# Layer-norm statistics reworked: direct broadcast mean, per-token variance columns and a diagonal matmul for the reciprocal deviation

A Trainium2 kernel in Tile, reviewed for correctness before it was run.

## The reference

~~~python
import math
import jax, jax.numpy as jnp
from jax import lax
import numpy as np
D_MODEL = 1024
BATCH = 1
SEQ = 256
DEPTH = 2
GRID_W = 64
CTX_LEN = 256
MIX_W = D_MODEL // 2
N_BRANCH = 4
CHUNK = 128
GMLP_GROUPS = 4
GMLP_GD = MIX_W // GMLP_GROUPS
CONV_W = 31
MLSTM_HEADS = 4
MLSTM_DH = MIX_W // MLSTM_HEADS
QK_CONV = 3
POOL_WINDOWS = (2, 4, 8, 16)
POOL_GD = MIX_W // len(POOL_WINDOWS)
D_FF = 128 * ((8 * D_MODEL // 3 + 127) // 128)
ALPHA = (2 * DEPTH) ** 0.25
BETA = (8 * DEPTH) ** -0.25
LN_EPS = 1e-6
FFN_RES = 0.5
OFF_A = 0
OFF_B = OFF_A + 2 * MIX_W
OFF_C = OFF_B + 2 * MIX_W
OFF_C_GATES = OFF_C + 3 * MIX_W
OFF_C_O = OFF_C_GATES + 4 * MLSTM_HEADS
OFF_D = OFF_C_O + MIX_W
OFF_G = OFF_D + MIX_W
IN_COLS = OFF_G + N_BRANCH * D_MODEL
kernel_name = "hybrid_gated_branch_dit_trunk"
def _norm_f32(x):
    xf = x.astype(jnp.float32)
    mu = jnp.mean(xf, axis=-1, keepdims=True)
    var = jnp.mean(jnp.square(xf - mu), axis=-1, keepdims=True)
    return (xf - mu) * lax.rsqrt(var + LN_EPS)
def layer_norm(x, g, b):
    return (_norm_f32(x) * g + b).astype(x.dtype)
def modulate(h, mods, s):
    return h * (1 + mods[..., s, 1, :]) + mods[..., s, 0, :]
def residual(h, y, mods, s, g, b, r):
    return layer_norm(ALPHA * h + r * mods[..., s, 2, :] * y, g, b)
def pos_emb_2d(rows):
    quarter = D_MODEL // 4
    t = jnp.arange(rows * GRID_W)
    r = (t // GRID_W).astype(jnp.float32)
    col = (t % GRID_W).astype(jnp.float32)
    freqs = jnp.exp(-math.log(10000.0) * jnp.arange(quarter, dtype=jnp.float32) / quarter)
    er = r[:, None] * freqs
    ec = col[:, None] * freqs
    return jnp.concatenate([jnp.sin(er), jnp.cos(er), jnp.sin(ec), jnp.cos(ec)], axis=-1)
def swiglu_ffn(h, w_in, w_out):
    a = h @ w_in
    return (jax.nn.silu(a[..., :D_FF]) * a[..., D_FF:]) @ w_out
def depthwise_conv(x, w):
    k = w.shape[0]
    return lax.conv_general_dilated(
        x, w[:, None, :], window_strides=(1,), padding=[(k // 2, k - 1 - k // 2)],
        dimension_numbers=('NWC', 'WIO', 'NWC'), feature_group_count=x.shape[-1])
def gmlp_mixer(p, ln_g, ln_b, ws, bs):
    B, N, _ = p.shape
    a = jax.nn.gelu(p)
    u, v = a[..., :MIX_W], a[..., MIX_W:]
    v = layer_norm(v, ln_g, ln_b).reshape(B, N // CHUNK, CHUNK, GMLP_GROUPS, GMLP_GD)
    z = jnp.einsum('gts,bcsgd->bctgd', ws, v) + bs.T[:, :, None]
    return u * z.reshape(B, N, MIX_W)
def conv_module(p, w, b, ln_g, ln_b):
    a = p[..., :MIX_W] * jax.nn.sigmoid(p[..., MIX_W:])
    a = depthwise_conv(a, w) + b
    return jax.nn.silu(layer_norm(a, ln_g, ln_b))
def _heads(t):
    B, N, _ = t.shape
    return t.astype(jnp.float32).reshape(B, N, MLSTM_HEADS, MLSTM_DH).transpose(0, 2, 1, 3)
def _gates(pg):
    g = pg.astype(jnp.float32).reshape(pg.shape[0], pg.shape[1], 4, MLSTM_HEADS).transpose(2, 0, 3, 1)
    return g[0], jax.nn.log_sigmoid(g[1]), g[2], jax.nn.log_sigmoid(g[3])
def _chunked(t):
    B, H, N = t.shape[:3]
    return jnp.moveaxis(t.reshape((B, H, N // CHUNK, CHUNK) + t.shape[3:]), 2, 0)
def _unchunk(t):
    t = jnp.moveaxis(t, 0, 2)
    return t.reshape(t.shape[:2] + (t.shape[2] * t.shape[3],) + t.shape[4:])
def _flip(t):
    return jnp.flip(t, axis=2)
def zero_state(b):
    return (jnp.zeros((b, MLSTM_HEADS, MLSTM_DH, MLSTM_DH), jnp.float32),
            jnp.zeros((b, MLSTM_HEADS, MLSTM_DH), jnp.float32),
            jnp.zeros((b, MLSTM_HEADS), jnp.float32))
def _state_update(state, k, v, li, b):
    C, n, m = state
    b_end = b[..., -1]
    logw = b_end[..., None] - b + li
    m_new = jnp.maximum(b_end + m, jnp.max(logw, axis=-1))
    w = jnp.exp(logw - m_new[..., None])
    decay = jnp.exp(b_end + m - m_new)
    C_new = decay[..., None, None] * C + jnp.einsum('bhs,bhsv,bhsk->bhvk', w, v, k)
    n_new = decay[..., None] * n + jnp.einsum('bhs,bhsk->bhk', w, k)
    return (C_new, n_new, m_new)
def _chunk_step(state, xs):
    q, k, v, li, lf = xs
    C, n, m = state
    b = jnp.cumsum(lf, axis=-1)
    seen = jnp.tril(jnp.ones((CHUNK, CHUNK), dtype=bool))
    d = jnp.where(seen, b[..., :, None] - b[..., None, :] + li[..., None, :], -jnp.inf)
    inter = b + m[..., None]
    m_t = jnp.maximum(inter, jnp.max(d, axis=-1))
    s = jnp.einsum('bhtk,bhsk->bhts', q, k) * jnp.exp(d - m_t[..., None])
    w_inter = jnp.exp(inter - m_t)
    num = jnp.einsum('bhts,bhsv->bhtv', s, v) + w_inter[..., None] * jnp.einsum('bhvk,bhtk->bhtv', C, q)
    den = jnp.sum(s, axis=-1) + w_inter * jnp.einsum('bhk,bhtk->bht', n, q)
    h = num / jnp.maximum(jnp.abs(den), jnp.exp(-m_t))[..., None]
    return _state_update(state, k, v, li, b), h
def _state_step(state, xs):
    k, v, li, lf = xs
    return _state_update(state, k, v, li, jnp.cumsum(lf, axis=-1)), None
def mlstm_scan(q, k, v, li, lf, state):
    state, h = lax.scan(_chunk_step, state, tuple(_chunked(t) for t in (q, k, v, li, lf)))
    return _unchunk(h), state
def mlstm_final_state(k, v, li, lf, state):
    state, _ = lax.scan(_state_step, state, tuple(_chunked(t) for t in (k, v, li, lf)))
    return state
def _mlstm_k(pk, w_k):
    return _heads(jax.nn.silu(depthwise_conv(pk, w_k))) * MLSTM_DH ** -0.5
def mlstm_mixer(pc, qk_conv_w, ln_g, st_f, st_b):
    B, N, _ = pc.shape
    q = _heads(jax.nn.silu(depthwise_conv(pc[..., :MIX_W], qk_conv_w[:, :MIX_W])))
    k = _mlstm_k(pc[..., MIX_W:2 * MIX_W], qk_conv_w[:, MIX_W:])
    v = _heads(pc[..., 2 * MIX_W:3 * MIX_W])
    li_f, lf_f, li_b, lf_b = _gates(pc[..., 3 * MIX_W:3 * MIX_W + 4 * MLSTM_HEADS])
    o = pc[..., 3 * MIX_W + 4 * MLSTM_HEADS:]
    h_f, st_f = mlstm_scan(q, k, v, li_f, lf_f, st_f)
    h_b, st_b = mlstm_scan(_flip(q), _flip(k), _flip(v), _flip(li_b), _flip(lf_b), st_b)
    h = _norm_f32(h_f + _flip(h_b)).transpose(0, 2, 1, 3).reshape(B, N, MIX_W)
    return jax.nn.sigmoid(o) * (h * ln_g).astype(pc.dtype), st_f, st_b
def mlstm_context_states(h_ctx, w_kvg, b_kvg, w_k):
    pc = h_ctx @ w_kvg + b_kvg
    k = _mlstm_k(pc[..., :MIX_W], w_k)
    v = _heads(pc[..., MIX_W:2 * MIX_W])
    li_f, lf_f, li_b, lf_b = _gates(pc[..., 2 * MIX_W:])
    st0 = zero_state(h_ctx.shape[0])
    return (mlstm_final_state(k, v, li_f, lf_f, st0),
            mlstm_final_state(_flip(k), _flip(v), _flip(li_b), _flip(lf_b), st0))
def pool_mixer(p, w, scale):
    B, N, _ = p.shape
    pf = p.astype(jnp.float32)
    cs = jnp.concatenate([jnp.zeros((B, 1, MIX_W), jnp.float32), jnp.cumsum(pf, axis=1)], axis=1)
    t = jnp.arange(N)
    outs = []
    for g, win in enumerate(POOL_WINDOWS):
        lo, hi = win // 2, win - 1 - win // 2
        start = jnp.clip(t - lo, 0, N)
        stop = jnp.clip(t + hi + 1, 0, N)
        sl = slice(g * POOL_GD, (g + 1) * POOL_GD)
        mean = (cs[:, stop, sl] - cs[:, start, sl]) / (stop - start).astype(jnp.float32)[:, None]
        outs.append(mean - pf[..., sl])
    d = jnp.stack(outs, axis=2)
    y = jnp.einsum('bngd,gde->bnge', d, w.astype(jnp.float32)).reshape(B, N, MIX_W)
    return (y * scale).astype(p.dtype)
def gated_merge(branches, pg, w_branch, w_out):
    B, N, _ = pg.shape
    ys = jnp.stack(branches, axis=2)
    proj = jnp.einsum('bnim,imd->bnid', ys, w_branch)
    gate = jax.nn.sigmoid(pg.reshape(B, N, N_BRANCH, D_MODEL))
    return jnp.sum(gate * proj, axis=2) @ w_out
def token_mixer(h, lw, st_f, st_b):
    p = h @ lw['w_in'] + lw['b_in']
    y_a = gmlp_mixer(p[..., OFF_A:OFF_B], lw['gmlp_ln_g'], lw['gmlp_ln_b'], lw['gmlp_ws'], lw['gmlp_bs'])
    y_b = conv_module(p[..., OFF_B:OFF_C], lw['conv_w'], lw['conv_b'], lw['conv_ln_g'], lw['conv_ln_b'])
    y_c, st_f, st_b = mlstm_mixer(p[..., OFF_C:OFF_D], lw['qk_conv_w'], lw['mlstm_ln_g'], st_f, st_b)
    y_d = pool_mixer(p[..., OFF_D:OFF_G], lw['pool_w'], lw['pool_scale'])
    y = gated_merge([y_a, y_b, y_c, y_d], p[..., OFF_G:], lw['w_branch'], lw['w_out'])
    return y, st_f, st_b
def setup_inputs(seed: int = 0) -> dict:
    key = jax.random.key(seed)
    ks = jax.random.split(key, 32)
    def nrm(k, shape, s):
        return jax.random.normal(k, shape, jnp.float32) * s
    d = D_MODEL
    b_in = nrm(ks[11], (DEPTH, IN_COLS), 0.02)
    f_bias = jnp.linspace(3.0, 6.0, MLSTM_HEADS, dtype=jnp.float32) + nrm(ks[12], (DEPTH, 2, MLSTM_HEADS), 0.1)
    fo = OFF_C_GATES
    b_in = b_in.at[:, fo + MLSTM_HEADS:fo + 2 * MLSTM_HEADS].set(f_bias[:, 0])
    b_in = b_in.at[:, fo + 3 * MLSTM_HEADS:fo + 4 * MLSTM_HEADS].set(f_bias[:, 1])
    return {
        'x': nrm(ks[0], (BATCH, SEQ, d), 1.0),
        'c': nrm(ks[1], (BATCH, d), 1.0),
        'ctx': nrm(ks[2], (BATCH, CTX_LEN, d), 1.0),
        'c_ctx': nrm(ks[3], (d,), 1.0),
        'w_ada': nrm(ks[4], (DEPTH, d, 9 * d), 0.5 * d ** -0.5),
        'b_ada': nrm(ks[5], (DEPTH, 9 * d), 0.02),
        'ln_g': 1.0 + nrm(ks[6], (DEPTH, 3, d), 0.05),
        'ln_b': nrm(ks[7], (DEPTH, 3, d), 0.02),
        'ffn_w_in': nrm(ks[8], (DEPTH, 2, d, 2 * D_FF), d ** -0.5),
        'ffn_w_out': nrm(ks[9], (DEPTH, 2, D_FF, d), BETA * D_FF ** -0.5),
        'w_in': nrm(ks[10], (DEPTH, d, IN_COLS), d ** -0.5),
        'b_in': b_in,
        'gmlp_ln_g': 1.0 + nrm(ks[13], (DEPTH, MIX_W), 0.05),
        'gmlp_ln_b': nrm(ks[14], (DEPTH, MIX_W), 0.02),
        'gmlp_ws': nrm(ks[15], (DEPTH, GMLP_GROUPS, CHUNK, CHUNK), CHUNK ** -0.5),
        'gmlp_bs': 1.0 + nrm(ks[16], (DEPTH, GMLP_GROUPS, CHUNK), 0.05),
        'conv_w': nrm(ks[17], (DEPTH, CONV_W, MIX_W), CONV_W ** -0.5),
        'conv_b': nrm(ks[18], (DEPTH, MIX_W), 0.02),
        'conv_ln_g': 1.0 + nrm(ks[19], (DEPTH, MIX_W), 0.05),
        'conv_ln_b': nrm(ks[20], (DEPTH, MIX_W), 0.02),
        'qk_conv_w': nrm(ks[21], (DEPTH, QK_CONV, 2 * MIX_W), QK_CONV ** -0.5),
        'mlstm_ln_g': 1.0 + nrm(ks[22], (DEPTH, MIX_W), 0.05),
        'pool_w': nrm(ks[23], (DEPTH, len(POOL_WINDOWS), POOL_GD, POOL_GD), POOL_GD ** -0.5),
        'pool_scale': 1.0 + nrm(ks[24], (DEPTH, MIX_W), 0.05),
        'w_branch': nrm(ks[25], (DEPTH, N_BRANCH, MIX_W, d), MIX_W ** -0.5),
        'w_out': nrm(ks[26], (DEPTH, d, d), BETA * d ** -0.5),
    }
def reference(x, c, ctx, c_ctx, w_ada, b_ada, ln_g, ln_b, ffn_w_in, ffn_w_out, w_in, b_in,
              gmlp_ln_g, gmlp_ln_b, gmlp_ws, gmlp_bs, conv_w, conv_b, conv_ln_g, conv_ln_b,
              qk_conv_w, mlstm_ln_g, pool_w, pool_scale, w_branch, w_out):
    n_lat = x.shape[1]
    rows = n_lat // GRID_W
    x = x + pos_emb_2d(rows).astype(x.dtype)[None]
    h_ctx = ctx
    for l in range(DEPTH):
        last = l == DEPTH - 1
        lw = {'w_in': w_in[l], 'b_in': b_in[l], 'gmlp_ln_g': gmlp_ln_g[l], 'gmlp_ln_b': gmlp_ln_b[l],
              'gmlp_ws': gmlp_ws[l], 'gmlp_bs': gmlp_bs[l], 'conv_w': conv_w[l], 'conv_b': conv_b[l],
              'conv_ln_g': conv_ln_g[l], 'conv_ln_b': conv_ln_b[l], 'qk_conv_w': qk_conv_w[l],
              'mlstm_ln_g': mlstm_ln_g[l], 'pool_w': pool_w[l], 'pool_scale': pool_scale[l],
              'w_branch': w_branch[l], 'w_out': w_out[l]}
        mod_x = (jax.nn.silu(c) @ w_ada[l] + b_ada[l]).reshape(c.shape[0], 1, 3, 3, D_MODEL)
        mod_c = (jax.nn.silu(c_ctx) @ w_ada[l] + b_ada[l]).reshape(3, 3, D_MODEL)
        x = residual(x, swiglu_ffn(modulate(x, mod_x, 0), ffn_w_in[l, 0], ffn_w_out[l, 0]),
                     mod_x, 0, ln_g[l, 0], ln_b[l, 0], FFN_RES)
        h_ctx = residual(h_ctx, swiglu_ffn(modulate(h_ctx, mod_c, 0), ffn_w_in[l, 0], ffn_w_out[l, 0]),
                         mod_c, 0, ln_g[l, 0], ln_b[l, 0], FFN_RES)
        cm = modulate(h_ctx, mod_c, 1)
        if last:
            st_f, st_b = mlstm_context_states(cm, w_in[l, :, OFF_C + MIX_W:OFF_C_O],
                                              b_in[l, OFF_C + MIX_W:OFF_C_O], qk_conv_w[l, :, MIX_W:])
        else:
            st0 = zero_state(h_ctx.shape[0])
            y_ctx, st_f, st_b = token_mixer(cm, lw, st0, st0)
            h_ctx = residual(h_ctx, y_ctx, mod_c, 1, ln_g[l, 1], ln_b[l, 1], 1.0)
        y_x, _, _ = token_mixer(modulate(x, mod_x, 1), lw, st_f, st_b)
        x = residual(x, y_x, mod_x, 1, ln_g[l, 1], ln_b[l, 1], 1.0)
        x = residual(x, swiglu_ffn(modulate(x, mod_x, 2), ffn_w_in[l, 1], ffn_w_out[l, 1]),
                     mod_x, 2, ln_g[l, 2], ln_b[l, 2], FFN_RES)
        if not last:
            h_ctx = residual(h_ctx, swiglu_ffn(modulate(h_ctx, mod_c, 2), ffn_w_in[l, 1], ffn_w_out[l, 1]),
                             mod_c, 2, ln_g[l, 2], ln_b[l, 2], FFN_RES)
    return x
_drawn_inputs = setup_inputs
def setup_inputs(seed=0):
    import zlib
    import numpy as np
    out = dict(_drawn_inputs(seed))
    spreads = {}
    factors = {'ctx': 6.701,
     'c_ctx': 3.417,
     'b_ada': 4.926,
     'gmlp_ln_g': 38.753,
     'gmlp_ln_b': 55.267,
     'gmlp_bs': 21.78,
     'conv_b': 8.0,
     'conv_ln_g': 21.918,
     'conv_ln_b': 56.3,
     'qk_conv_w': 4.81,
     'mlstm_ln_g': 31.263,
     'pool_scale': 37.671}
    for name, (base, spread) in spreads.items():
        noise = np.random.default_rng([zlib.crc32(name.encode()), seed]).standard_normal(out[name].shape)
        drawn = base * np.exp(spread * noise) if base else spread * noise
        out[name] = __import__('jax').numpy.asarray(drawn.astype(out[name].dtype))
    for name, factor in factors.items():
        out[name] = (out[name] * factor).astype(out[name].dtype)
    return out
~~~

## The kernel before

This version passed the check below.

Parts that the change does not touch are left out, as marked.

~~~python
import math
from contextlib import ExitStack
import numpy as np
import concourse.bass as bass
import concourse.tile as tile
from concourse import mybir
from concourse._compat import with_exitstack
F32 = mybir.dt.float32
F32R = mybir.dt.float32r
AF = mybir.ActivationFunctionType
ALU = mybir.AluOpType
PSUM = bass.MemoryType.PSUM
D = 1024
T = 256
DEPTH = 2
DFF = 2816
NJ = DFF // 128
MW = 512
ALPHA = (2 * DEPTH) ** 0.25
EPS = 1e-6
WINS = (2, 4, 8, 16)
OFF_B = 1024
OFF_C = 2048
OFF_GT = 3584
OFF_O = 3600
OFF_D = 4112
OFF_G = 4624
PARTS = ((0, 6), (6, 14), (14, 22))
LAG = 4
AHEAD = 2
HEAD = 3
PUMPS = ((3, 3), (3, 0), (3, 1))
PLAIN = []
MID = (0, 1, 2)
_COLS = {}
# ... lines 36 to 42 left out
NCOL = _n
ORDER = ('B mD A V mA K O mB mC', 'B mD A V mA K O mB mC')
LEAD = ((-3, -19, -18, -14, -28, -19, -4, 28, 1), (0, -2, 0, 0, -5, 0, 0, 37, -4))
SLOW = (1.2, 1.05)
RR = (3, 2)
CHUNKS = {"A": ("Av", "Au"), "V": ("v",), "O": ("o",)}
MERGE = {"mA": 0, "mB": 1, "mC": 2, "mD": 3}
ROWS = ("bv", "bgv", "gg", "gb", "bs")
@with_exitstack
def trunk_kernel(ctx: ExitStack, tc: tile.TileContext, I: dict, out: bass.AP):
    nc = tc.nc
    const = ctx.enter_context(tc.tile_pool(name="const", bufs=1))
    wp = ctx.enter_context(tc.tile_pool(name="wp", bufs=3))
    xp = ctx.enter_context(tc.tile_pool(name="xp", bufs=8))
    bp = ctx.enter_context(tc.tile_pool(name="bp", bufs=33))
    sp = ctx.enter_context(tc.tile_pool(name="sp", bufs=4))
    psm = ctx.enter_context(tc.tile_pool(name="psm", bufs=5, space=PSUM))
    psx = ctx.enter_context(tc.tile_pool(name="psx", bufs=3, space=PSUM))
# ... lines 61 to 64 left out
    def blk(s="b", dt=F32, w=512):
        return bp.tile([128, 520], dt, tag="b", name=nm(s))[:, :w]
    class Lower:
        def __init__(self, t):
            self.t = t
        def __getitem__(self, i):
# ... lines 71 to 74 left out
    def mmb(s="mm"):
        return psm.tile([128, 512], F32, tag="mm", name=nm(s))
    def aux(s="ax"):
        return psx.tile([128, 512], F32, tag="ax", name=nm(s))
    def small(w, s="s"):
        return sp.tile([128, w], F32, tag=f"s{w}", name=nm(s))
    V, S, G_ = nc.vector, nc.scalar, nc.gpsimd
# ... lines 82 to 89 left out
    tt, stt = (counted(f, 70, 1.05) for f in (V.tensor_tensor, V.scalar_tensor_tensor))
    ts, scan = counted(V.tensor_scalar, 70, 0.55), counted(V.tensor_tensor_scan, 70, 1.05)
    def mm(o, w, x, **kw):
        n = size(o)
        work["pe"] += n * 1.69 if w.dtype == F32 else max(n * 0.42, 108 if n > 128 else 213)
        nc.tensor.matmul(o, w, x, **kw)
    def act(o, i, f, **kw):
        S.activation(o, i, f, **kw)
    def split(hi, lo, src, scale=None):
        if scale is None:
            act(hi, src, AF.Copy)
            tt(out=lo, in0=src, in1=hi.bitcast(F32), op=ALU.subtract)
        else:
            act(hi, src, AF.Copy, scale=scale)
            stt(out=lo, in0=src, scalar=scale, in1=hi.bitcast(F32), op0=ALU.mult, op1=ALU.subtract)
    def wload(ap, n=1024):
        raw = wp.tile([128, 1024], F32, tag="raw", name=nm("raw"), bufs=4)
        nc.sync.dma_start(raw[:, :n], ap)
        hi = wp.tile([128, 1024], F32R, tag="hi", name=nm("hi"), bufs=4)
        lo = wp.tile([128, 1024], F32R, tag="lo", name=nm("lo"), bufs=4)
        split(hi[:, :n], lo[:, :n], raw[:, :n])
        return hi, lo
    def mm3(ps, wh, wl, xh, xl, start, stop):
        mm(ps, wh, xh, start=start, stop=False)
        mm(ps, wh, xl, start=False, stop=False)
        mm(ps, wl, xh, start=False, stop=stop)
    ident = const.tile([128, 128], F32, name="ident")
    masks = const.tile([128, 2, 128], F32, name="masks")
    def sel(r):
        return ident[0:64, r:r + 1].to_broadcast([64, 128])
    identr = const.tile([128, 64], F32R, name="identr")
    def stack(o, c, src):
        act(o[0:64, c], src[0:64, c], AF.Copy)
        tt(out=o[64:128, c], in0=src[0:64, c], in1=o[0:64, c].bitcast(F32), op=ALU.subtract)
    def spread(o, r, x):
        mm(o, identr[:, r:r + 1].to_broadcast([128, 128]), x, start=True, stop=True)
    ones = {}
    for n in (512, 1024):
        ones[n] = const.tile([128, 128], F32, name=f"ones{n}")
        V.memset(ones[n], 1.0 / n)
    one_row = const.tile([64, T], F32, name="one_row")
    V.memset(one_row, 1.0)
    eps = const.tile([128, 1], F32, name="eps")
    V.memset(eps, EPS)
    cur = {}
    def load_c():
        c = sp.tile([128, 2080], F32, tag="big", name=nm("cbc"), bufs=1)[:, :2 * D]
        for v in range(2):
            q = slice(v * D, v * D + D)
            nc.sync.dma_start(c[:, q], I["cvec"][q].partition_broadcast(128))
            act(c[:, q], c[:, q], AF.Silu)
        cur["c"] = c.rearrange("p (v d) -> p v d", v=2)
        cur["junk"] = sp.tile([128, D], mybir.dt.bfloat16, tag="pd", name=nm("junk"), bufs=6)
    ccol = const.tile([128, 8, 2], F32, name="ccol")
    nc.sync.dma_start(ccol, I["ccol"])
    nc.sync.dma_start(ident, I["ident"])
    for r in (slice(0, 64), slice(64, 128)):
        act(identr[r], ident[r, r], AF.Copy)
    act(ccol, ccol, AF.Silu)
    load_c()
    cols = [const.tile([128, NCOL], F32, name=f"cols{l}") for l in range(DEPTH)]
    pos = const.tile([128, 272], F32, name="pos")
# ... lines 152 to 154 left out
    ah = [const.tile([128, 512], F32, name=f"ah{k}") for k in range(8)]
    mod, gp, bpc, gate = {}, {}, {}, {}
    def mods(l, s):
        m = const.tile([128, 2, 24], F32, name=f"mod{l}{s}")
        mod[l, s] = m
        first = (l, s) == (0, 0)
        order = ([] if first else [c * 8 + k for k in range(8) for c in (1, 0)]) + [16 + k for k in range(8)]
        for n, t in enumerate(order):
            w = wp.tile([128, D], F32, tag="raw", name=nm("ada"), bufs=4)
# ... lines 164 to 168 left out
            if n == 15 and not first:
                g = const.tile([128, 2, 8], F32, name=f"gp{l}{s}")
                b = const.tile([128, 2, 8], F32, name=f"bp{l}{s}")
# ... lines 172 to 175 left out
                    tt(out=sc, in0=sc, in1=col(l, "b_ada", s * 24 + 8, 8), op=ALU.add)
                    stt(out=g[:, v], in0=sc, scalar=1.0, in1=col(pl, "ln_g", pk * 8, 8), op0=ALU.add, op1=ALU.mult)
                    stt(out=b[:, v], in0=sc, scalar=1.0, in1=col(pl, "ln_b", pk * 8, 8), op0=ALU.add, op1=ALU.mult)
                    tt(out=b[:, v], in0=b[:, v], in1=sh, op=ALU.add)
                gp[l, s], bpc[l, s] = g, b
        gt = const.tile([128, 2, 8], F32, name=f"gate{l}{s}")
        for v in range(2):
            tt(out=gt[:, v], in0=m[:, v, 16:24], in1=col(l, "b_ada", s * 24 + 16, 8), op=ALU.add)
        if s != 1:
            ts(out=gt, in0=gt, scalar1=0.5, scalar2=None, op0=ALU.mult)
        gate[l, s] = gt
    bg = []
    def pump(n):
        while n > 0 and bg:
            try:
                next(bg[0])
                n -= 1
            except StopIteration:
                bg.pop(0)
    def finish(g):
        for _ in g:
            pass
        if g in bg:
            bg.remove(g)
    def vcols(s):
        return slice(s * T, s * T + T)
    class Norm:
        def __init__(self, n, tiles, pre=False):
            self.n, self.tiles, self.pre, self.bc = n, tiles, pre, {}
        def arrive(self, m, cs):
            d = self.tiles[m]
            if m == 0:
                p = aux("sh")
                mm(p[:, cs], ones[self.n], d[:, cs], start=True, stop=True)
                self.sh = blk("sh")
                act(self.sh[:, cs], p[:, cs], AF.Copy, scale=self.n / 128.0)
            if m == 0 or not self.pre:
                tt(out=d[:, cs], in0=d[:, cs], in1=self.sh[:, cs], op=ALU.subtract)
            if m == 0 and self.pre:
                for t in self.tiles[1:]:
                    tt(out=t[:, cs], in0=t[:, cs], in1=self.sh[:, cs], op=ALU.subtract)
            sq = blk("sq")
            if m == len(self.tiles) - 1 and self.pre:
                tt(out=sq[:, cs], in0=d[:, cs], in1=d[:, cs], op=ALU.mult)
            else:
                act(sq[:, cs], d[:, cs], AF.Square)
            if m == len(self.tiles) - 2 and self.pre:
                act(sp.tile([128, 1], F32, tag="dmy", name=nm("dmy"), bufs=1), sq[:, cs.start:cs.start + 1], AF.Sqrt)
            if m == 0:
                self.q = sq
            else:
                if m == 1:
                    self.s = blk("lns")
                tt(out=self.q[:, cs], in0=self.q[:, cs], in1=sq[:, cs], op=ALU.add)
                tt(out=self.s[:, cs], in0=(self.tiles[0] if m == 1 else self.s)[:, cs], in1=d[:, cs], op=ALU.add)
        def finish(self, s):
            H = slice(0, 64)
            p = aux("st")
            for i, x in enumerate((self.q, self.s)):
                for q in range(2):
                    mm(p[32 * q:32 * q + 32, i * 128:i * 128 + 128], ones[self.n][:, 0:32],
                                     x[:, s * T + q * 128:s * T + q * 128 + 128], start=True, stop=True)
            e2, mu = p[H, 0:128], p[H, 128:256]
            m = sp.tile([64, 128], F32, tag="lnm", name=nm("lnm"), bufs=2)
            v = sp.tile([64, 128], F32, tag="lnv", name=nm("lnv"), bufs=2)
            b, c = aux("bcm"), aux("bcr")
            act(m, mu, AF.Copy)
            tt(out=v, in0=m, in1=m, op=ALU.mult)
            for q in range(2):
                mm(b[:, q * 128:q * 128 + 128], sel(32 * q), m, start=True, stop=True)
            tt(out=v, in0=e2, in1=v, op=ALU.subtract)
            act(v, v, AF.Sqrt, bias=eps[H])
            V.reciprocal(v, v)
            for q in range(2):
                mm(c[:, q * 128:q * 128 + 128], sel(32 * q), v, start=True, stop=True)
            self.bc[s] = b[:, 0:T], c[:, 0:T]
        def center(self, m, s, o):
            c = vcols(s)
            tt(out=o[:, c], in0=self.tiles[m][:, c], in1=self.bc[s][0], op=ALU.subtract)
        def scale(self, m, s, o):
            c = vcols(s)
            tt(out=o[:, c], in0=o[:, c], in1=self.bc[s][1], op=ALU.mult)
    def xtiles():
        return ([xp.tile([128, 512], F32R, tag="xh", name=nm("xh")) for _ in range(8)],
                [xp.tile([128, 512], F32R, tag="xl", name=nm("xl")) for _ in range(8)])
    def start(mid):
        xh, xl = xtiles()
        g = const.tile([128, 2, 8], F32, name="gp00")
        b = const.tile([128, 8, 2], F32, name="bp00")
        m = const.tile([128, 2, 8], F32, name="sc00")
        p = aux("shift")
        tiles, rows = [], None
        ws = {}
        def load(u):
            ws[u] = [blk("shw") for _ in range(4)]
            for i in range(4):
                nc.sync.dma_start(ws[u][i], I["wshift"][u, i])
        load(0)
        nc.sync.dma_start(cols[0], I["cols"][0])
        nc.sync.dma_start(pos, I["pos"])
        for u in range(4):
            wa = []
            for k in (2 * u, 2 * u + 1):
                wa.append(wp.tile([128, D], F32, tag="raw", name=nm("ada"), bufs=4))
                nc.sync.dma_start(wa[-1], I["wada"][0, 8 + k])
            for k in (2 * u, 2 * u + 1):
                nc.sync.dma_start(ah[k], I["xc"][k])
            if u < 3:
                load(u + 1)
            if u % 2 == 0:
                rows = aux("row")
            r = rows[0:2, (u % 2) * 256:(u % 2) * 256 + 256]
            for i in range(8):
                mm(r, ccol[:, i], ws[u][i // 2][:, (i % 2) * 256:(i % 2) * 256 + 256], start=i == 0, stop=i == 7)
            rs = blk("row")[0:2, 0:256]
            act(rs, r, AF.Copy)
            for k in (2 * u, 2 * u + 1):
                w = wa[k % 2]
                for v in range(2):
                    V.tensor_tensor_reduce(out=cur["junk"], in0=w, in1=cur["c"][:, v], scale=1.0, scalar=0.0,
                                           op0=ALU.mult, op1=ALU.add, accum_out=m[:, v, k:k + 1])
                ts(out=g[:, :, k], in0=m[:, :, k], scalar1=col(0, "b_ada", 8 + k), scalar2=1.0, op0=ALU.add, op1=ALU.add)
                mm(p[:, 2 * k:2 * k + 2], rs[:, (k % 2) * 128:(k % 2) * 128 + 128], ident[0:2, 0:2],
                                 start=True, stop=True)
                act(b[:, k], p[:, 2 * k:2 * k + 2], AF.Identity, bias=col(0, "b_ada", k))
                x3 = ah[k][:, T:].rearrange("p (r c) -> p r c", c=64)
                pk = (pos[:, 4 * k:4 * k + 4].rearrange("p (r c) -> p r c", c=1) if k < 4 else
                      pos[:, 16 + (k - 4) * 64:80 + (k - 4) * 64].rearrange("p (r c) -> p r c", r=1))
                G_.tensor_tensor(out=x3, in0=x3, in1=pk.to_broadcast([128, 4, 64]), op=ALU.add)
                xf = blk("xf")
                for v in range(2):
                    act(xf[:, vcols(v)], ah[k][:, vcols(v)], AF.Identity, scale=g[:, v, k:k + 1], bias=b[:, k, v:v + 1])
                split(xh[k], xl[k], xf)
            if u in MID:
# ... lines 310 to 312 left out
        for k in range(8):
            act(ah[k], ah[k], AF.Copy, scale=ALPHA)
        for l in range(DEPTH):
            for s in range(3):
                a = const.tile([128, 2, 8], F32, name=f"alg{l}{s}")
                ts(out=a[:, 0], in0=col(l, "ln_g", s * 8, 8), scalar1=ALPHA, scalar2=None, op0=ALU.mult)
                ts(out=a[:, 1], in0=col(l, "ln_b", s * 8, 8), scalar1=ALPHA, scalar2=None, op0=ALU.mult)
                alg[l, s] = a
        return xh, xl, tiles
    alg = {}
    class Boundary:
        def __init__(self, nrm, l, s, nl, ns_, keep, rest):
            self.nrm, self.ls, self.nx, self.keep, self.rest = nrm, (l, s), (nl, ns_), keep, rest
            self.xh, self.xl = xtiles()
            self.xf = {}
        def apply(self, v, ks):
            nrm = self.nrm
            c = vcols(v)
            for k in ks:
                z, xf = ah[k], blk("xf")
                if v:
                    self.xf[k] = xf
                nrm.scale(k, v, z)
                act(xf[:, c], z[:, c], AF.Identity, scale=gp[self.nx][:, v, k:k + 1], bias=bpc[self.nx][:, v, k:k + 1])
                split(self.xh[k][:, c], self.xl[k][:, c], xf[:, c])
        def carry(self, v):
            a = alg[self.ls]
            c = vcols(v)
            if v in self.keep:
                for k in range(8):
                    act(ah[k][:, c], ah[k][:, c], AF.Identity, scale=a[:, 0, k:k + 1], bias=a[:, 1, k:k + 1])
        def later(self, order):
            for v in order:
                if v not in self.keep:
                    for k in range(8):
                        self.nrm.center(k, v, ah[k])
                        self.apply(v, range(k, k + 1))
                        yield
        def prep(self, v):
            if v not in self.nrm.bc:
                self.nrm.finish(v)
                for k in range(HEAD):
                    self.nrm.center(k, v, ah[k])
                self.apply(v, range(HEAD))
                for k in range(HEAD, 8):
                    self.nrm.center(k, v, ah[k])
                for w, go in self.rest:
                    go()
                    self.nrm.finish(w)
                self.apply(v, range(HEAD, 8))
            else:
                for k in range(8):
                    self.nrm.center(k, v, ah[k])
                self.apply(v, range(8))
    def ktile(w, k):
# ... lines 368 to 370 left out
    def mmk(tiles, xh, xl, c):
        n = len(xh)
        for k in range(n):
            for p, wh, wl in tiles:
                mm3(p[:, c], ktile(wh, k), ktile(wl, k), xh[k][:, c], xl[k][:, c], k == 0, k == n - 1)
    def head_tiles(tiles, bd, order, cs):
        for v in order:
            if cs.start <= v * T:
                bd.prep(v)
                mmk(tiles, bd.xh, bd.xl, vcols(v))
        for v in order:
            if cs.start <= v * T:
                bd.carry(v)
    def out_tiles(load, gh, gl, cs, order, evac, lag):
        n = len(gh)
        for m in range(8 - lag):
            wh, wl = load(m)
            p = mmb()
            mmk([(p, wh, wl)], gh, gl, cs)
            evac(m, p, cs, order)
        late = []
        for m in range(8 - lag, 8):
            wh, wl = load(m)
            late.append((m, mmb(), wh, wl))
        todo = []
        for i, v in enumerate(order if lag else ()):
            def go(v=v):
                for m, p, wh, wl in late:
                    mmk([(p, wh, wl)], gh, gl, vcols(v))
                    evac(m, p, vcols(v), (v,))
            if i:
                todo.append((v, go))
            else:
                go()
        return todo
    def resid(m, ps, l, s, sets):
        for v in sets:
            stt(out=ah[m][:, vcols(v)], in0=ps[:, vcols(v)], scalar=gate[l, s][:, v, m:m + 1],
                in1=ah[m][:, vcols(v)], op0=ALU.mult, op1=ALU.add)
    def ffn_tiles(l, w, js):
        tiles = []
        for j in js:
            for h in range(2):
                wh, wl = wload(I["ffn_in"][l, w, j, h])
                tiles.append((mmb(), wh, wl))
        return tiles
    def first_tiles(n):
        if n < 2:
            return ffn_tiles(0, 0, (n,))
        tiles = []
        for h in range(2):
            raw = wp.tile([128, D], F32, tag="raw", name=nm("raw"), bufs=4)
            nc.sync.dma_start(raw, I["ffn_in"][0, 0, n, h])
            hi, lo = [blk("wh", F32R) for _ in range(2)], [blk("wl", F32R) for _ in range(2)]
            for i in range(2):
                split(hi[i], lo[i], raw[:, i * 512:i * 512 + 512])
            tiles.append((aux() if h else mmb(), hi, lo))
        return tiles
    def ffn(l, w, bd, first, cs, order, np_, nm_=1):
        s = 2 * w
        nrm = Norm(1024, ah, True)
        xh, xl = first[:2] if bd is None else (bd.xh, bd.xl)
        rest = None
        for pi, (j0, j1) in enumerate(PARTS):
            gh, gl = [], []
            j = j0
            while j < j1:
                js = list(range(len(first[2]) // 2 if bd is None else 2)) if j == 0 else [j]
                tiles = first[2] if j == 0 and bd is None else ffn_tiles(l, w, js)
                if j == 0 and bd is not None:
                    head_tiles(tiles, bd, order, cs)
                elif j == 0:
                    mmk(tiles, xh, xl, cs)
                else:
                    for t in tiles:
                        mmk([t], xh, xl, cs)
                for i, jj in enumerate(js):
                    sg = blk("sg")
                    act(sg[:, cs], tiles[2 * i][0][:, cs], AF.Silu)
                    tt(out=sg[:, cs], in0=sg[:, cs], in1=tiles[2 * i + 1][0][:, cs], op=ALU.mult)
                    a, b = blk2("gh", cs, F32R)
                    split(a[:, cs], b[:, cs], sg[:, cs])
                    gh.append(a)
                    gl.append(b)
                    pump(np_)
                j += len(js)
            if pi == 0:
                finish_gate(l, s)
            fin = pi == len(PARTS) - 1
            def evac(m, p, c, vs):
                resid(m, p, l, s, vs)
# ... lines 462 to 464 left out
            rest = out_tiles(lambda m: wload(I["ffn_out"][l, w, m, :, j0 * 128:j1 * 128], (j1 - j0) * 128),
                             gh, gl, cs, order, evac, LAG if fin and len(order) > 1 else 0)
        return nrm, rest
    mgen = {(l, s): mods(l, s) for l in range(DEPTH) for s in range(3)}
# ... lines 469 to 471 left out
    def mixer(l, bd, cs, sets, order):
# ... lines 473 to 475 left out
        def pump():
            while tasks and work["v"] * SLOW[l] < work["pe"] + lead[0]:
                turn[0] += 1
                t = tasks[turn[0] % min(len(tasks), RR[l])]
                try:
                    next(t[2])
                except StopIteration:
                    tasks.remove(t)
        def push(name, g):
            tasks.append((steps.index(name), len(tasks), g))
            tasks.sort(key=lambda t: t[:2])
        def finish(name):
            for t in [t for t in tasks if t[0] <= steps.index(name)]:
                for _ in t[2]:
                    pass
                tasks.remove(t)
        nset = len(sets)
        N = nset * T
        hasctx = 0 in sets
        order_x = [v for v in order if v in sets]
        every = slice(0, 512)
        steps = ORDER[l].split()
        plan = []
        for n in steps:
            if n in MERGE:
                i = MERGE[n]
                for m2 in range(4):
                    plan += [("br", i * 4 + m2), ("G", i * 8 + 2 * m2), ("G", i * 8 + 2 * m2 + 1)]
            elif n in CHUNKS:
                plan += [(g, h) for g in CHUNKS[n] for h in range(4)]
            else:
# ... lines 507 to 509 left out
        def chunk(key):
            n = plan.index(key)
            for x in plan[n:n + 1 + AHEAD]:
                if x not in ready:
                    w = I["w_" + x[0]][l]
                    w = w[x[1] // 4, x[1] % 4] if x[0] == "br" else w[x[1]]
                    if plain(x):
                        ready[x] = wp.tile([128, 1024], F32, tag="raw", name=nm("raw"), bufs=4)
# ... lines 518 to 522 left out
        def plain(key):
            return not hasctx and key in PLAIN
        def inproj(grp, i, c=cs):
            w = chunk((grp, i))
            p = mmb()
            if plain((grp, i)):
                for k in range(8):
                    mm(p[:, c], w[:, k * 128:k * 128 + 128], bd.xf[k][:, c], start=k == 0, stop=k == 7)
                return p
            wh, wl = w
            for k in range(8):
                q = slice(k * 128, k * 128 + 128)
                mm3(p[:, c], wh[:, q], wl[:, q], xh[k][:, c], xl[k][:, c], k == 0, k == 7)
            return p
        def tokproj(grp, toks):
            ps = {t: mmb() for t in toks}
            for i in range(4):
                wh, wl = chunk((grp, i))
                for t in toks:
                    for kk in range(2):
                        k = 2 * i + kk
                        q = slice(kk * 512, kk * 512 + 512)
                        c = slice(t * 128, t * 128 + 128)
                        st, sp_ = k == 0, k == 7
                        mm(ps[t], xh[k][:, c], wh[:, q], start=st, stop=False)
                        mm(ps[t], xl[k][:, c], wh[:, q], start=False, stop=False)
                        mm(ps[t], xh[k][:, c], wl[:, q], start=False, stop=sp_)
            return ps
        def v3(ap):
            return ap.rearrange("p (s t) -> p s t", t=T)
        def padded(w, s="pd"):
            if 2 * w <= 520:
                return blk(s, F32, 2 * w).rearrange("p (s t) -> p s t", t=w)
            t = sp.tile([128, 2, 286], F32, tag="pd", name=nm(s), bufs=6)
# ... lines 557 to 621 left out
        def conv_in():
            wv = sp.tile([128, 124], F32, tag="cw", name=nm("cw"), bufs=1)
            ts(out=wv, in0=col(l, "conv_w", 0, 124), scalar1=0.5, scalar2=None, op0=ALU.mult)
            hb = sp.tile([128, 4], F32, tag="chb", name=nm("chb"), bufs=1)
# ... lines 626 to 674 left out
        def gmlp_in():
# ... lines 676 to 692 left out
            def run():
                mv = sp.tile([128, 4, 2], F32, tag="gmv", name=nm("gmv"), bufs=1)
# ... lines 695 to 700 left out
                rs = sp.tile([128, 4], F32, tag="grs", name=nm("grs"), bufs=1)
# ... lines 702 to 724 left out
        KSC = (MW // 4) ** -0.5
        R = slice(0, 64)
        dirs = ((0, slice(0, 32)), (1, slice(32, 64)))
        X = {}
# ... lines 729 to 747 left out
        def gates_v_in():
            raw = wp.tile([128, 1024], F32, tag="raw", name=nm("raw"), bufs=4)
            nc.sync.dma_start(raw[:, :128], I["w_gt"][l])
            hi = wp.tile([128, 1024], F32R, tag="hi", name=nm("hi"), bufs=4)
            lo = wp.tile([128, 1024], F32R, tag="lo", name=nm("lo"), bufs=4)
# ... lines 753 to 766 left out
            vaug = sp.tile([128, 2080], F32, tag="big", name=nm("vaug"), bufs=1).rearrange("p (t h c) -> p t h c", t=4, h=4)
# ... lines 768 to 774 left out
        def rows_run():
# ... lines 776 to 817 left out
            cb = sp.tile([128, 2, 4, 64], F32, tag="colb", name=nm("colb"), bufs=1)
# ... lines 819 to 822 left out
            wc = sp.tile([128, 2, 64], F32, tag="wcols", name=nm("wcols"), bufs=1)
# ... lines 824 to 831 left out
        def head_run(h):
# ... lines 833 to 852 left out
            for s in sets:
# ... lines 854 to 888 left out
                for ti in range(2):
                    t = 2 * s + ti
                    pn_ = aux("num")
                    pv = pn_[:, :260].rearrange("p (d c) -> p d c", c=130)
                    for d in range(2):
                        if d == 0:
                            terms = [(0, 0)] if ti == 0 else [(1, 0), (2, 1)]
                        else:
                            terms = [(0, 0), (1, 1)] if ti == 0 else [(2, 1)]
                        ops = [(Sx[d][:, bi], vaug[:, 2 * s + st, h, 0:129]) for bi, st in terms]
                        if s == 1:
                            ops.append((qw[:, d * T + ti * 128:d * T + ti * 128 + 128], cst[:, d, 0:129]))
                        for n, (x, y) in enumerate(ops):
                            mm(pv[:, d, 0:129], x, y, start=n == 0, stop=n == len(ops) - 1)
                    dn = small(2, "dn")
                    em = cb[:, 1, t].rearrange("p (d x) -> p d x", x=32)[:, :, h]
                    stt(out=dn, in0=pv[:, :, 128], scalar=-1.0, in1=em, op0=ALU.mult, op1=ALU.max)
                    tt(out=dn, in0=pv[:, :, 128], in1=dn, op=ALU.max)
                    V.reciprocal(dn, dn)
                    c = slice(h * 128, h * 128 + 128)
                    act(hs[t][:, c], pv[:, 0, 0:128], AF.Copy, scale=dn[:, 0:1])
                    stt(out=hs[t][:, c], in0=pv[:, 1, 0:128], scalar=dn[:, 1:2], in1=hs[t][:, c], op0=ALU.mult, op1=ALU.add)
                    yield
        og = []
        def o_in():
            ob = sp.tile([128, 4], F32, tag="ob", name=nm("ob"), bufs=1)
            ts(out=ob, in0=col(l, "b_o", 0, 4), scalar1=0.5, scalar2=None, op0=ALU.mult)
            for h in range(4):
                po = inproj("o", h)
                og.append(blk("og"))
                act(og[h][:, cs], po[:, cs], AF.Tanh, scale=0.5, bias=ob[:, h:h + 1])
                pump()
        def mlstm_out():
            hs = X["hs"]
            hg = sp.tile([128, 4], F32, tag="hg", name=nm("hg"), bufs=1)
            ts(out=hg, in0=col(l, "mlstm_g", 0, 4), scalar1=0.5, scalar2=None, op0=ALU.mult)
            for t in toks:
                mv = sp.tile([128, 4, 2], F32, tag="hmv", name=nm("hmv"), bufs=2)
                for h in range(4):
                    st = small(6, "hst")
                    V.bn_stats(st, hs[t][:, h * 128:h * 128 + 128])
                    V.bn_aggr(mv[:, h], st)
                rs = small(4, "hrs")
                ts(out=rs, in0=mv[:, :, 1], scalar1=EPS, scalar2=None, op0=ALU.add)
                act(rs, rs, AF.Sqrt)
                V.reciprocal(rs, rs)
                for h in range(4):
                    c = slice(h * 128, h * 128 + 128)
                    ts(out=hs[t][:, c], in0=hs[t][:, c], scalar1=mv[:, h, 0:1], scalar2=rs[:, h:h + 1],
                       op0=ALU.subtract, op1=ALU.mult)
            for h in range(4):
                p = aux("hT")
                c = slice(h * 128, h * 128 + 128)
                for t in toks:
                    nc.tensor.transpose(p[:, t * 128:t * 128 + 128], hs[t][:, c], ident)
                z = blk("yc")
                act(z[:, cs], p[:, cs], AF.Copy, scale=hg[:, h:h + 1])
                stt(out=z[:, cs], in0=og[h][:, cs], scalar=1.0, in1=z[:, cs], op0=ALU.add, op1=ALU.mult)
                yc.append(z)
        mg = []
        hbg = sp.tile([128, 32], F32, tag="hbg", name=nm("hbg"), bufs=1)
        ts(out=hbg, in0=col(l, "b_g", 0, 32), scalar1=0.5, scalar2=None, op0=ALU.mult)
        def merge(i, y, scale):
            first = not mg
            yh, yl = [], []
            for k in range(4):
                a, b = blk2("yh", cs, F32R)
                split(a[:, cs], b[:, cs], y[k][:, cs], scale)
                yh.append(a)
                yl.append(b)
            for m2 in range(4):
                bh, bl = chunk(("br", i * 4 + m2))
                for mm_ in range(2):
# ... lines 962 to 964 left out
                    for k in range(4):
                        c = slice(k * 256 + mm_ * 128, k * 256 + mm_ * 128 + 128)
                        mm3(pp[:, cs], bh[:, c], bl[:, c], yh[k][:, cs], yl[k][:, cs], k == 0, k == 3)
                    th = blk("th")
                    act(th[:, cs], pg[:, cs], AF.Tanh, scale=0.5, bias=hbg[:, i * 8 + m:i * 8 + m + 1])
                    if first:
                        if m % 2 == 0:
# ... lines 972 to 978 left out
        for n, x in zip(steps, LEAD[l]):
            lead[0] = 1000 * x
            finish(n)
            if n == "B":
                push("mB", conv_in())
                if not hasctx:
                    push("V", bd.later(order))
            elif n == "A":
                push("mA", gmlp_in())
            elif n == "V":
                push("K", gates_v_in())
            elif n == "K":
                for h in range(4):
                    push("mC", kq_in(h))
                    pump()
            elif n == "O":
                o_in()
            else:
                if n == "mC":
                    mlstm_out()
                i = MERGE[n]
                merge(i, (ya, yb, yc, yd)[i], 0.5 if n == "mB" else None)
        gh, gl = [], []
        for k in range(8):
            a, b = blk2("mh", cs, F32R)
            split(a[:, cs], b[:, cs], mg[k][:, cs], 0.5)
            gh.append(a)
            gl.append(b)
        finish_gate(l, 1)
        nrm = Norm(1024, ah, True)
        def evac(m, p, c, vs):
            resid(m, p, l, 1, vs)
            nrm.arrive(m, c)
        rest = out_tiles(lambda m: chunk(("o2", m)), gh, gl, cs, order_x, evac, LAG if nset > 1 else 0)
        return nrm, rest
    full, xonly = slice(0, 512), slice(T, 512)
    order = (1, 0)
    x0 = start(first_tiles)
    bg += [mgen[0, 0], mgen[0, 1], mgen[0, 2]]
    nrm, rest = ffn(0, 0, None, x0, full, order, *PUMPS[0])
    finish(mgen[0, 1])
    finish(mgen[0, 2])
    bd = Boundary(nrm, 0, 0, 0, 1, (0, 1), rest)
    nrm, rest = mixer(0, bd, full, (0, 1), order)
    load_c()
    bd = Boundary(nrm, 0, 1, 0, 2, (0, 1), rest)
    bg += [mgen[1, 0], mgen[1, 1], mgen[1, 2]]
    nrm, rest = ffn(0, 1, bd, None, full, order, *PUMPS[1])
    finish(mgen[1, 0])
    bd = Boundary(nrm, 0, 2, 1, 0, (0, 1), rest)
    nrm, rest = ffn(1, 0, bd, None, full, order, *PUMPS[2])
    finish(mgen[1, 1])
    finish(mgen[1, 2])
    bd = Boundary(nrm, 1, 0, 1, 1, (1,), rest)
    nrm, rest = mixer(1, bd, xonly, (1,), order)
    bd = Boundary(nrm, 1, 1, 1, 2, (1,), rest)
    nrm, rest = ffn(1, 1, bd, None, xonly, (1,), 0, 0)
    nrm.finish(1)
    for k in range(8):
        nrm.center(k, 1, ah[k])
    for k in range(8):
        z, o = ah[k], blk("o")
        nrm.scale(k, 1, z)
        g, b = col(1, "ln_g", 16 + k), col(1, "ln_b", 16 + k)
        if k % 2:
            ts(out=o[:, xonly], in0=z[:, xonly], scalar1=g, scalar2=b, op0=ALU.mult, op1=ALU.add)
        else:
            act(o[:, xonly], z[:, xonly], AF.Identity, scale=g, bias=b)
        nc.sync.dma_start(out[k], o[:, xonly])
def _pos_table():
# ... lines 1049 to 1061 left out
def _layout(a):
    o = {}
    L = DEPTH
# ... lines 1065 to 1071 left out
    o["wshift"] = a["w_ada"][0, :, :D].reshape(4, 2, 128, 4, 256).transpose(3, 0, 2, 1, 4).reshape(4, 4, 128, 512)
    o["ident"] = np.eye(128, dtype=np.float32)
    i = np.arange(128)
    f = np.where(i[None, :] >= i[:, None], 0.0, 1e30)
# ... lines 1076 to 1078 left out
    for w in WINS:
        lo, hi = w // 2, w - 1 - w // 2
        inv.append(1.0 / (np.clip(t + hi + 1, 0, T) - np.clip(t - lo, 0, T)))
    o["invc"] = np.stack(inv).astype(np.float32).reshape(2, 512)
    o["wada"] = a["w_ada"].transpose(0, 2, 1).reshape(L, 72, 128, D)
# ... lines 1084 to 1133 left out
def kernel(**inputs):
# ... lines 1135 to 1139 left out
    for name, a in arrays.items():
        feeds[f"in_{name}"] = a
        aps[name] = nc.dram_tensor(f"in_{name}", a.shape, mybir.dt.from_np(a.dtype), kind="ExternalInput").ap()
    out = nc.dram_tensor("out_0_dram", (8, 128, T), F32, kind="ExternalOutput").ap()
# ... lines 1144 to 1149 left out
~~~

## The change

The change shortens the chain between the last residual tile and the normalised output. The mean is broadcast by one all-ones matmul. The moments used for the variance are computed with tokens on partitions, so the square root and reciprocal touch only four columns, and the result is spread back over the partitions through a scaled identity. Where only one token set is live, the last tile's square and value go straight to accumulating matmuls, which removes two vector adds from the critical path. The PSUM tile for statistics and the `sel` helper are no longer needed.

~~~diff
--- before.py
+++ after.py
@@ -114,10 +114,8 @@
         mm(ps, wh, xl, start=False, stop=False)
         mm(ps, wl, xh, start=False, stop=stop)
     ident = const.tile([128, 128], F32, name="ident")
     masks = const.tile([128, 2, 128], F32, name="masks")
-    def sel(r):
-        return ident[0:64, r:r + 1].to_broadcast([64, 128])
     identr = const.tile([128, 64], F32R, name="identr")
     def stack(o, c, src):
         act(o[0:64, c], src[0:64, c], AF.Copy)
         tt(out=o[64:128, c], in0=src[0:64, c], in1=o[0:64, c].bitcast(F32), op=ALU.subtract)
@@ -199,10 +197,10 @@
             bg.remove(g)
     def vcols(s):
         return slice(s * T, s * T + T)
     class Norm:
-        def __init__(self, n, tiles, pre=False):
-            self.n, self.tiles, self.pre, self.bc = n, tiles, pre, {}
+        def __init__(self, n, tiles, pre=False, alone=False):
+            self.n, self.tiles, self.pre, self.alone, self.bc = n, tiles, pre, alone, {}
         def arrive(self, m, cs):
             d = self.tiles[m]
             if m == 0:
                 p = aux("sh")
@@ -221,34 +219,38 @@
                 act(sq[:, cs], d[:, cs], AF.Square)
             if m == len(self.tiles) - 2 and self.pre:
                 act(sp.tile([128, 1], F32, tag="dmy", name=nm("dmy"), bufs=1), sq[:, cs.start:cs.start + 1], AF.Sqrt)
             if m == 0:
-                self.q = sq
+                self.q, self.s = [sq], []
+            elif m == len(self.tiles) - 1 and self.alone:
+                self.q.append(sq)
+                self.s.append(d)
             else:
                 if m == 1:
-                    self.s = blk("lns")
-                tt(out=self.q[:, cs], in0=self.q[:, cs], in1=sq[:, cs], op=ALU.add)
-                tt(out=self.s[:, cs], in0=(self.tiles[0] if m == 1 else self.s)[:, cs], in1=d[:, cs], op=ALU.add)
+                    self.s.append(blk("lns"))
+                a, b = self.q[0], self.s[0]
+                tt(out=a[:, cs], in0=a[:, cs], in1=sq[:, cs], op=ALU.add)
+                tt(out=b[:, cs], in0=(self.tiles[0] if m == 1 else b)[:, cs], in1=d[:, cs], op=ALU.add)
         def finish(self, s):
-            H = slice(0, 64)
-            p = aux("st")
-            for i, x in enumerate((self.q, self.s)):
-                for q in range(2):
-                    mm(p[32 * q:32 * q + 32, i * 128:i * 128 + 128], ones[self.n][:, 0:32],
-                                     x[:, s * T + q * 128:s * T + q * 128 + 128], start=True, stop=True)
-            e2, mu = p[H, 0:128], p[H, 128:256]
-            m = sp.tile([64, 128], F32, tag="lnm", name=nm("lnm"), bufs=2)
-            v = sp.tile([64, 128], F32, tag="lnv", name=nm("lnv"), bufs=2)
+            n, cs = self.n, vcols(s)
             b, c = aux("bcm"), aux("bcr")
-            act(m, mu, AF.Copy)
-            tt(out=v, in0=m, in1=m, op=ALU.mult)
-            for q in range(2):
-                mm(b[:, q * 128:q * 128 + 128], sel(32 * q), m, start=True, stop=True)
+            for i, x in enumerate(self.s):
+                mm(b[:, 0:T], ones[n], x[:, cs], start=i == 0, stop=i == len(self.s) - 1)
+            ops = [(j, x, t) for i in range(len(self.q)) for j, x in ((0, self.q[i]), (1, self.s[i])) for t in range(2)]
+            for i, (j, x, t) in enumerate(ops):
+                o, k = T + 4 * j + 2 * t, s * T + t * 128
+                mm(c[:, o:o + 2], x[:, k:k + 128], ones[n][:, 0:2], start=i == 0, stop=i == len(ops) - 1)
+            e2, mu = c[:, T:T + 4], c[:, T + 4:T + 8]
+            v = sp.tile([128, 4], F32, tag="lnv", name=nm("lnv"), bufs=2)
+            act(v, mu, AF.Square)
             tt(out=v, in0=e2, in1=v, op=ALU.subtract)
-            act(v, v, AF.Sqrt, bias=eps[H])
+            act(v, v, AF.Sqrt, bias=eps)
             V.reciprocal(v, v)
-            for q in range(2):
-                mm(c[:, q * 128:q * 128 + 128], sel(32 * q), v, start=True, stop=True)
+            dg = blk("dg")
+            for t in range(2):
+                ts(out=dg[:, t * 128:t * 128 + 128], in0=ident, scalar1=v[:, 2 * t:2 * t + 1], scalar2=float(n),
+                   op0=ALU.mult, op1=ALU.mult)
+            mm(c[:, 0:T], ones[n], dg[:, 0:T], start=True, stop=True)
             self.bc[s] = b[:, 0:T], c[:, 0:T]
         def center(self, m, s, o):
             c = vcols(s)
             tt(out=o[:, c], in0=self.tiles[m][:, c], in1=self.bc[s][0], op=ALU.subtract)
@@ -427,9 +429,9 @@
             tiles.append((aux() if h else mmb(), hi, lo))
         return tiles
     def ffn(l, w, bd, first, cs, order, np_, nm_=1):
         s = 2 * w
-        nrm = Norm(1024, ah, True)
+        nrm = Norm(1024, ah, True, len(order) == 1)
         xh, xl = first[:2] if bd is None else (bd.xh, bd.xl)
         rest = None
         for pi, (j0, j1) in enumerate(PARTS):
             gh, gl = [], []
@@ -1004,9 +1006,9 @@
             split(a[:, cs], b[:, cs], mg[k][:, cs], 0.5)
             gh.append(a)
             gl.append(b)
         finish_gate(l, 1)
-        nrm = Norm(1024, ah, True)
+        nrm = Norm(1024, ah, True, nset == 1)
         def evac(m, p, c, vs):
             resid(m, p, l, 1, vs)
             nrm.arrive(m, c)
         rest = out_tiles(lambda m: chunk(("o2", m)), gh, gl, cs, order_x, evac, LAG if nset > 1 else 0)
~~~

## The check

The check is the build for the chip, then a run in the instruction-level simulator with its race detector on. The run must end, and the outputs must be finite and agree with the reference within bounds. The ways it can end:

A. it passes
B. a data race: two accesses to the same memory (SBUF, PSUM or DRAM) that nothing orders, a PSUM bank conflict among them
C. a semaphore race: a wait that different increments can meet, or an increment or clear that is not ordered with a wait and can change what the wait sees
D. deadlock or hang: instructions wait on each other for ever, whether the build finds the cycle, the simulator stops, or the run times out
E. NaN or inf turns up in an output or on the way
F. wrong values: finite, but they differ from the reference by more than the check allows
G. a read of memory that was never written or still holds another tile's data, or an access out of bounds
H. the build refuses the kernel: no space, an operand or instruction that the hardware rules do not allow, or a check of the builder such as low-precision accumulation
I. the chip stops the program with an error

## The review, before the run

**PSUM accumulation in bank `c` (least obvious hardware rule).** The list `ops` writes columns 256..263 with `start=i == 0` on the first matmul only.
- By the Trainium skill's page on PSUM, that flag clears the written-bits of the whole 2 KiB bank over the quadrants written, here all four. The later `start=False` matmuls therefore overwrite at their first touch of a column and add at the second.
- With `alone`, the order is q0/t0, q0/t1, s0/t0, s0/t1, then the same for index 1. Each column pair gets one overwrite and one add. A fresh start per column pair would not have been wrong by itself, but the single start is correct in both modes.
- The final `mm(c[:, 0:T], ones[n], dg[:, 0:T], start=True, stop=True)` clears bits, not data. It depends on `dg`, hence on `v`, so the reads of `e2` and `mu` are already done.

**Engines on one bank.** ACT reads `mu` into `v`. DVE then reads `e2` with `in1=v`, so the two reads are ordered by data. The closing matmul follows through `dg`. Bank `b` is written by PE and read only by `center`. Tile supplies the semaphores.

**Indices.** `x[:, k:k+128]` is stationary and `ones[n][:, 0:2]` moving, giving [128 tokens, 2] sums divided by n.
- `o = T + 4*j + 2*t` gives e2 in 256..259 and mu in 260..263, matching the slices.
- `v[:, 2*t:2*t+1]` is the reciprocal deviation of block t.
- `ident * v * n` under `1/n` ones returns v[token] on every partition. n is 512 or 1024, so the scaling is exact.
- Column 264 is within 512. The parameter `s` and tile `c` are not shadowed by the loops.

**List lengths.** Without `alone`, `q` and `s` have one entry each. With it, two each: `[sq0, sq7]` and `[lns, ah[7]]`. `alone` is set by `len(order) == 1` or `nset == 1`, exactly where the lag is 0 and `arrive(7, cs)` comes once. The in-place `center` on `ah[7]` comes after PE's reads, a tracked WAR.

**Slots of `psx` (3).**
- Before, `finish` held p and b, then b and c. Now it holds b and c: still two.
- Nested case in `prep(1)`: set 1's `c` is still needed by `apply(v, range(HEAD, 8))`, while set 0's `b'` and `c'` need slots. Set 1's `b` is freed by centers 3..7, issued before `finish(w)`. Three are live, as before. The late tiles are m 4..7, so no `aux("sh")` comes in between.
- In the second mixer `b'` and `c'` wait for `later`, also as before.

**Slots of `bp` (33); this place deserves the least trust.** `dg` adds one tile per `finish`.
- At FFN and mixer ends about 16 split tiles plus q, s and a few others are live, so there is room.
- For the convolution norm, `dg` is allocated after the last `sq` is dead and so takes an equal place, unless other work is issued between the two.
- The changed matmul counts also move `work["pe"]` by under 1 µs per call, which can shift background steps slightly. Parts of that code are not shown, so a small deadlock risk remains.

**Operands.** One PSUM input per DVE instruction. A pointer scalar with an immediate already occurs in `start`. `eps` is [128, 1] and now matches 128 partitions. All matmul operands are F32. `lnv` shrinks, so SBUF space is easier. No visible use of `sel` remains.

**Uninitialised reads.** All four columns of `v` and `dg[:, 0:256]` are written before use. `ident` is loaded at the start.

**Numerics.** Variance is still e2 − mu² on shifted data with eps. The mean is the same fp32 sum without a second pass.

Chances: A 81%, B 2%, C 1%, D 6%, E 1%, F 3%, G 2%, H 3%, I 1%.

Forecast: A

## The result

The version passed the check. It also gave the right result on a Trainium2 chip.

## An earlier try

An earlier version of this change read memory that it had not written, or went out of bounds:

~~~text
RuntimeError: Attempt to read data for sbuf tensor sq467_2915 (id: 438) accessed memory that's potentially conflicting with
  - sg333_2064 (line 66, id: 324)
~~~

From that version to this one:

~~~diff
--- before.py
+++ after.py
@@ -192,20 +192,20 @@
                 bg.pop(0)
     def finish(g):
         for _ in g:
             pass
         if g in bg:
             bg.remove(g)
     def vcols(s):
         return slice(s * T, s * T + T)
     class Norm:
-        def __init__(self, n, tiles, pre=False):
-            self.n, self.tiles, self.pre, self.bc = n, tiles, pre, {}
+        def __init__(self, n, tiles, pre=False, alone=False):
+            self.n, self.tiles, self.pre, self.alone, self.bc = n, tiles, pre, alone, {}
         def arrive(self, m, cs):
             d = self.tiles[m]
             if m == 0:
                 p = aux("sh")
                 mm(p[:, cs], ones[self.n], d[:, cs], start=True, stop=True)
                 self.sh = blk("sh")
                 act(self.sh[:, cs], p[:, cs], AF.Copy, scale=self.n / 128.0)
             if m == 0 or not self.pre:
                 tt(out=d[:, cs], in0=d[:, cs], in1=self.sh[:, cs], op=ALU.subtract)
@@ -215,19 +215,19 @@
             sq = blk("sq")
             if m == len(self.tiles) - 1 and self.pre:
                 tt(out=sq[:, cs], in0=d[:, cs], in1=d[:, cs], op=ALU.mult)
             else:
                 act(sq[:, cs], d[:, cs], AF.Square)
             if m == len(self.tiles) - 2 and self.pre:
                 act(sp.tile([128, 1], F32, tag="dmy", name=nm("dmy"), bufs=1), sq[:, cs.start:cs.start + 1], AF.Sqrt)
             if m == 0:
                 self.q, self.s = [sq], []
-            elif m == len(self.tiles) - 1 and self.pre and cs.start:
+            elif m == len(self.tiles) - 1 and self.alone:
                 self.q.append(sq)
                 self.s.append(d)
             else:
                 if m == 1:
                     self.s.append(blk("lns"))
                 a, b = self.q[0], self.s[0]
                 tt(out=a[:, cs], in0=a[:, cs], in1=sq[:, cs], op=ALU.add)
                 tt(out=b[:, cs], in0=(self.tiles[0] if m == 1 else b)[:, cs], in1=d[:, cs], op=ALU.add)
         def finish(self, s):
@@ -424,19 +424,19 @@
             raw = wp.tile([128, D], F32, tag="raw", name=nm("raw"), bufs=4)
             nc.sync.dma_start(raw, I["ffn_in"][0, 0, n, h])
             hi, lo = [blk("wh", F32R) for _ in range(2)], [blk("wl", F32R) for _ in range(2)]
             for i in range(2):
                 split(hi[i], lo[i], raw[:, i * 512:i * 512 + 512])
             tiles.append((aux() if h else mmb(), hi, lo))
         return tiles
     def ffn(l, w, bd, first, cs, order, np_, nm_=1):
         s = 2 * w
-        nrm = Norm(1024, ah, True)
+        nrm = Norm(1024, ah, True, len(order) == 1)
         xh, xl = first[:2] if bd is None else (bd.xh, bd.xl)
         rest = None
         for pi, (j0, j1) in enumerate(PARTS):
             gh, gl = [], []
             j = j0
             while j < j1:
                 js = list(range(len(first[2]) // 2 if bd is None else 2)) if j == 0 else [j]
                 tiles = first[2] if j == 0 and bd is None else ffn_tiles(l, w, js)
                 if j == 0 and bd is not None:
@@ -1001,19 +1001,19 @@
                 i = MERGE[n]
                 merge(i, (ya, yb, yc, yd)[i], 0.5 if n == "mB" else None)
         gh, gl = [], []
         for k in range(8):
             a, b = blk2("mh", cs, F32R)
             split(a[:, cs], b[:, cs], mg[k][:, cs], 0.5)
             gh.append(a)
             gl.append(b)
         finish_gate(l, 1)
-        nrm = Norm(1024, ah, True)
+        nrm = Norm(1024, ah, True, nset == 1)
         def evac(m, p, c, vs):
             resid(m, p, l, 1, vs)
             nrm.arrive(m, c)
         rest = out_tiles(lambda m: chunk(("o2", m)), gh, gl, cs, order_x, evac, LAG if nset > 1 else 0)
         return nrm, rest
     full, xonly = slice(0, 512), slice(T, 512)
     order = (1, 0)
     x0 = start(first_tiles)
     bg += [mgen[0, 0], mgen[0, 1], mgen[0, 2]]
~~~

## Which parts matter

Each of these was run through the same check:

- the change without its part at lines 118 to 119 (from `def sel(r):`) of the kernel before: passed the check

## Why

**Which columns each listed tile holds.** The earlier try decides this place. It held the last tile back on `self.pre and cs.start`. With two sets, `order` is `(1, 0)` and the lag is 4, so tile 7 arrives once per set:
- For set 1, `cs.start` is 256. The old test was true and put `sq` and `d` into the lists.
- For set 0, `cs.start` is 0. The square was added into `q[0]`, but set 1's entry stayed in the list.

`finish(0)` then reads columns 0 to 255 of set 1's `sq`. That tile had written only columns 256 to 511, so the other half still held an older tile. This fits the printed refusal, where `sq467_2915` is read over bytes of `sg333_2064`. By the code, the list would also have counted `ah[7]` twice in set 0's sum.

The passing version uses `elif m == len(self.tiles) - 1 and self.alone:`.
- `alone` comes from `len(order) == 1` in `ffn` and `nset == 1` in `mixer`, the cases with lag 0.
- There each tile arrives once, over columns 256 to 511, and the finish calls shown for those norms are for set 1. Every column read was written.
- With two sets the lists have one entry each, and each half is filled before that half is read.

**Written-bits in bank `c`.** Among the matmuls of `ops`, only the first, by `start=i == 0`, clears, and it covers all four quadrants of the bank. Each column pair then overwrites at its first matmul and, with `alone`, adds at its second. A slip would be a start on the first matmul of each column pair. With `alone`, the four pairs are all opened before any is continued. The start on columns 262 to 263 would clear the bits of 256 to 261, and the second-entry matmuls would overwrite the first entry's sums there. On the chip those statistics would be wrong; not run.

**Reuse of `c` for the broadcast.** `mm(c[:, 0:T], ones[n], dg[:, 0:T], start=True, stop=True)` writes other columns of the same bank. It needs `dg`, which needs `v`, which needs both reads of `mu` and `e2`. ACT reads `mu` before DVE reads `e2`, because DVE takes `v` as its other input.

**Scaling.** `dg` carries `v * n` on the diagonal and `ones[n]` holds 1/n, so each column of the product is that token's value on every partition. n is a power of two. Leaving out `scalar2=float(n)` would shrink the factor by n; not run.

**Slots.** `finish` now takes two `aux` tiles instead of three. `dg` adds one `bp` tile. With `alone`, the last `sq` lives until `finish`. The passing build shows that 33 slots suffice, but not how many remain free.

**`sel`.** The run that kept the helper also passed, so its removal makes no difference to the result.

The evidence does not settle the numeric margin.

## On a chip

This version also gave the right result on a Trainium2 chip, so for that run the chip agrees with the simulator's pass. What was shown gives neither the size of the error there nor any timing.

## The review in hindsight

The forecast was right. The deciding step was the line on list lengths: `alone` is set "exactly where the lag is 0 and `arrive(7, cs)` comes once". The earlier try failed at just that condition.

The review argued it by counting calls. It did not name the half-written tile that a wrong condition would let `finish` read. The "Uninitialised reads" line covers `v`, `dg` and `ident`, but not the second list entries. The least trust went to the `bp` slots, while the list condition was the place an earlier try had got wrong.

One statement is wrong: "A fresh start per column pair would not have been wrong by itself". On the chip that holds with one entry per list. With `alone`, the second-entry matmuls of the first three column pairs return to columns whose bits a later start in the same bank would have cleared, so the first sums there would be lost. The review had written out that order of matmuls in the same paragraph, and continuing the written-bits through it would have shown this. The slip did not touch the code as written, which uses a single start for these sums.

## What to carry to other kernels

When a partial result is kept as a list of tiles instead of being added into one, check for every later reader which columns each listed tile has written, call by call and in the order of the calls. A condition on the current slice does not by itself protect a list that a call for another slice reads afterwards.

When several accumulations share a PSUM bank and are interleaved, check for each 32-partition quadrant of the bank that the first matmul issued there carries the start flag (or, by the PSUM page's other way on trn2, that the region was memset to 0 and no matmul there carries it), that no later start falls there while a sum is still open, and that the accumulations use disjoint columns. Follow the written-bits through the real order of issue.
